# A change to a kernel

A Trainium2 kernel in Tile for eight cores. Each change is traced through the code before it is run; then its result is given, and at the end why.

## The inputs

From the reference program:

~~~python
D_MODEL = 2048
BATCH = 1
SEQ = 256
DEPTH = 2
EPS = 1e-6
D_FF = 4 * D_MODEL
GLA_HEADS = 4
GLA_DK = 128
GLA_DV = 256
GLA_GATE_RANK = 16
GLA_GATE_TAU = 16.0
GLA_CHUNK = 64
MOBA_HEADS = 8
MOBA_HD = 128
MOBA_BLOCK = 256
MOBA_TOPK = 3
MOBA_Q_CHUNK = 16
FOX_HEADS = 8
FOX_HD = 128
FOX_Q_BLOCK = 128
HGRN_HEADS = 8
HGRN_DK = 128
HGRN_DV = 128
HGRN_CHUNK = 64
EVEN_SIZES = (GLA_HEADS * GLA_DK, GLA_HEADS * GLA_DK, GLA_HEADS * GLA_DV, GLA_HEADS * GLA_DV, GLA_GATE_RANK,
              MOBA_HEADS * MOBA_HD, MOBA_HEADS * MOBA_HD, MOBA_HEADS * MOBA_HD)
EVEN_IN = 4 * GLA_HEADS * GLA_DK // 2 + 2 * GLA_HEADS * GLA_DV + GLA_GATE_RANK + 3 * MOBA_HEADS * MOBA_HD
EVEN_MIX = GLA_HEADS * GLA_DV + MOBA_HEADS * MOBA_HD
ODD_SIZES = (FOX_HEADS * FOX_HD, FOX_HEADS * FOX_HD, FOX_HEADS * FOX_HD, FOX_HEADS,
             HGRN_HEADS * HGRN_DK, HGRN_HEADS * HGRN_DK, HGRN_HEADS * HGRN_DV, HGRN_HEADS * HGRN_DV)
N_EVEN = (DEPTH + 1) // 2
N_ODD = DEPTH // 2
def setup_float32(seed: int = 0) -> dict:
    key = jax.random.key(0)
    ks = jax.random.split(key, 24)
    def nrm(k, shape, scale):
        return jax.random.normal(k, shape, F32) * scale
    def gain(k, shape):
        return 1.0 + 0.02 * jax.random.normal(k, shape, F32)
    return {
        "x": nrm(ks[0], (BATCH, SEQ, D_MODEL), 1.0),
        "ev_norm_mix": gain(ks[1], (N_EVEN, D_MODEL)),
        "ev_w_in": nrm(ks[2], (N_EVEN, D_MODEL, EVEN_IN), D_MODEL ** -0.5),
        "ev_gla_gate_w2": nrm(ks[3], (N_EVEN, GLA_GATE_RANK, GLA_HEADS * GLA_DK), GLA_GATE_RANK ** -0.5),
        "ev_gla_gate_b": nrm(ks[4], (N_EVEN, GLA_HEADS * GLA_DK), 0.1),
        "ev_gla_out_norm": gain(ks[5], (N_EVEN, GLA_DV)),
        "ev_w_out": nrm(ks[6], (N_EVEN, EVEN_MIX, D_MODEL), EVEN_MIX ** -0.5),
        "ev_norm_mlp": gain(ks[7], (N_EVEN, D_MODEL)),
        "ev_w_up": nrm(ks[8], (N_EVEN, D_MODEL, D_FF), D_MODEL ** -0.5),
        "ev_w_down": nrm(ks[9], (N_EVEN, D_FF, D_MODEL), D_FF ** -0.5),
        "od_norm_mix": gain(ks[10], (N_ODD, D_MODEL)),
        "od_w_in": nrm(ks[11], (N_ODD, D_MODEL, ODD_IN), D_MODEL ** -0.5),
        "od_fox_fgate_b": nrm(ks[12], (N_ODD, FOX_HEADS), 0.1),
        "od_hgrn_out_norm": gain(ks[13], (N_ODD, HGRN_DV)),
        "od_w_out": nrm(ks[14], (N_ODD, ODD_MIX, D_MODEL), ODD_MIX ** -0.5),
        "od_norm_mlp": gain(ks[15], (N_ODD, D_MODEL)),
        "od_w_up": nrm(ks[16], (N_ODD, D_MODEL, D_FF), D_MODEL ** -0.5),
        "od_w_down": nrm(ks[17], (N_ODD, D_FF, D_MODEL), D_FF ** -0.5),
        "hgrn_lb_raw": nrm(ks[18], (DEPTH, HGRN_HEADS * HGRN_DK), 0.1),
        "final_norm": gain(ks[19], (D_MODEL,)),
    }
def setup_float32(seed=0):
    import zlib
    import numpy as np
    out = dict(_drawn_inputs(seed))
    spreads = {}
    factors = {'ev_norm_mix': 2.694,
     'ev_gla_gate_b': 2.996,
     'ev_gla_out_norm': 6.095,
     'ev_norm_mlp': 3.018,
     'od_norm_mix': 5.65,
     'od_fox_fgate_b': 40.765,
     'od_hgrn_out_norm': 25.285,
     'od_norm_mlp': 15.767,
     'hgrn_lb_raw': 8.0,
     'final_norm': 24.712}
    for name, (base, spread) in spreads.items():
        noise = np.random.default_rng([zlib.crc32(name.encode()), seed]).standard_normal(out[name].shape)
        drawn = base * np.exp(spread * noise) if base else spread * noise
        out[name] = __import__('jax').numpy.asarray(drawn.astype(out[name].dtype))
    for name, factor in factors.items():
        out[name] = (out[name] * factor).astype(out[name].dtype)
    return out
def setup_inputs():
    return {k: jnp.asarray(v).astype(jnp.bfloat16) for k, v in setup_float32(0).items()}
~~~

## The kernel

This version passes the check below. Parts that the changes do not touch are left out, as marked.

~~~python
import numpy as np
import ml_dtypes
from concourse import mybir, bass
import concourse.tile as tile
BF = mybir.dt.bfloat16
F32 = mybir.dt.float32
AF = mybir.ActivationFunctionType
ALU = mybir.AluOpType
AX = mybir.AxisListType
RG = [list(range(8))]
NEG = -1.0e30
SC = 128.0 ** -0.5
def input_shard_spec():
    a = ("core_a", "core_b", "hbm")
    h = ("core_a", "core_b")
    return {
        "ev_gla_gate_w2": (None, None, h),
        "ev_gla_gate_b": (None, h),
        "ev_gla_out_norm": (None, "hbm"),
        "ev_w_out": (None, None, a),
        "ev_norm_mlp": (None, a),
        "ev_w_up": (None, None, a),
# ... lines 23 to 32 left out
def _tables():
    T = 128
    i = np.arange(T)
    s, t = i[:, None], i[None, :]
    W = np.zeros((T, 9, T), np.float32)
    M = np.zeros((T, 8, T), np.float32)
# ... lines 39 to 47 left out
    U = (s <= t).astype(np.float32)
# ... lines 49 to 59 left out
def kernel(tc, ins, outs):
# ... lines 61 to 73 left out
    ):
        K = Kern(tc, nc, ins, out, wp, cp, sp, pp, pid)
        K.consts(identf_d, identb_d, bfc_d, slopes_d)
        K.run()
class Kern:
    def __init__(self, tc, nc, ins, out, wp, cp, sp, pp, pid):
        self.tc, self.nc, self.ins, self.out = tc, nc, ins, out
        self.wp, self.cp, self.sp, self.pp, self.pid = wp, cp, sp, pp, pid
        self.wdmas = []
        self.depth = 3
    def acc(self, name, dt=F32, n=512):
        return self.pp.tile([128, n], dt, name=name, tag="acc", bufs=4)
    def big(self, name):
        return self.pp.tile([128, 512], F32, name=name, tag="big", bufs=2)
    def misc(self, name, dt=F32, n=512):
        return self.pp.tile([128, n], dt, name=name, tag="misc", bufs=2)
    def consts(self, identf_d, identb_d, bfc_d, slopes_d):
        nc, cp, sp, ins = self.nc, self.cp, self.sp, self.ins
        self.x = []
        for h in range(2):
            t = sp.tile([128, 2048], BF, name="xh", tag=f"part{h}")
            self.x.append(t)
        nc.sync.dma_start(out=self.x[0][:], in_=ins["x"][0, 0:128, :])
        self.identb = cp.tile([128, 128], BF, name="identb")
        nc.sync.dma_start(out=self.identb[:], in_=identb_d[:, :])
        g16 = cp.tile([16, 128], BF, name="g16")
        nc.scalar.dma_start(out=g16[:], in_=ins["ev_norm_mix"][0].rearrange("(k p) -> k p", p=128))
        nc.scalar.preload_act_table_set("natural_log_exp_and_others")
        self.identf = cp.tile([128, 128], F32, name="identf")
        nc.scalar.dma_start(out=self.identf[:], in_=identf_d[:, :])
        self.onesf = cp.tile([128, 128], F32, name="onesf")
        nc.vector.memset(self.onesf[:], 1.0)
        self.onesb = cp.tile([128, 128], BF, name="onesb")
        nc.vector.memset(self.onesb[:], 1.0)
        self.eps = cp.tile([128, 1], F32, name="eps")
        nc.vector.memset(self.eps[:], 1e-6)
        self.one = cp.tile([128, 1], F32, name="one")
# ... lines 111 to 114 left out
    def warm(self, n):
        ps = self.big("warm")
        for i in range(n):
            self.nc.tensor.matmul(ps[:, 0:128], lhsT=self.onesb[:], rhs=self.onesb[:], start=True, stop=True)
    def x_gain(self):
        nc, cp = self.nc, self.cp
        pg = self.misc("pg16", BF, 1024)
        nc.tensor.transpose(pg[:, 0:16], self.g16[:], self.identb[0:16, 0:16])
        self.g0 = cp.tile([128, 16], F32, name="g0")
        nc.vector.tensor_copy(self.g0[:], pg[:, 0:16])
    def x_prep(self, half):
        nc, sp = self.nc, self.sp
        x = self.x[half]
        e = sp.tile([128, 8, 258], BF, name="hall", tag=f"hall{half}", bufs=1)
        for i in range(2):
            ps = self.acc("pxt", BF, 1024)
            for k in range(8):
                c = (i * 8 + k) * 128
                nc.tensor.transpose(ps[:, k * 128 : k * 128 + 128], x[:, c : c + 128], self.identb[:])
            n = 4 if i == 0 else 2
            nc.vector.tensor_tensor(
                e[:, 4 * i : 4 * i + n, 0:256].rearrange("p r (j t) -> p r j t", j=2),
                ps[:, 0 : n * 256].rearrange("p (r j t) -> p r j t", r=n, j=2),
                self.g0[:, 8 * i : 8 * i + 2 * n].rearrange("p (r j) -> p r j", j=2).unsqueeze(3).to_broadcast([128, n, 2, 128]),
                ALU.mult,
            )
            for k in range(2 * n, 8):
                nc.scalar.activation(e[:, 4 * i + k // 2, (k % 2) * 128 : (k % 2) * 128 + 128], ps[:, k * 128 : k * 128 + 128], AF.Copy, scale=self.g0[:, 8 * i + k : 8 * i + k + 1])
        sq = sp.tile([128, 2048], BF, name="xsq", tag=f"yall{half}0", bufs=1)
        ss = sp.tile([128, 1], F32, name="ss", tag="ss", bufs=4)
        nc.scalar.activation(sq[:], x[:], AF.Square, accum_out=ss[:])
        self.e[half] = e
        self.ss0[half] = ss
    def h_init(self, half):
        nc, sp = self.nc, self.sp
        hh = sp.tile([128, 2, 128], F32, name="h0", tag=f"h0{half}", bufs=1)
        px = self.misc("px", BF, 1024)
        for j in range(2):
            nc.tensor.transpose(px[:, j * 128 : j * 128 + 128], self.xin[:, half, j * 128 : j * 128 + 128], self.identb[:])
        nc.vector.tensor_copy(hh[:], px[:, 0:256].rearrange("p (a t) -> p a t", a=2))
        self.h[half] = hh
    def loads2(self):
        nc, cp, ins = self.nc, self.cp, self.ins
        self.w2 = cp.tile([17, 128], BF, name="w2")
        nc.gpsimd.dma_start(out=self.w2[0:16, :], in_=ins["ev_gla_gate_w2"][0])
        nc.gpsimd.dma_start(out=self.w2[16:17, :], in_=ins["ev_gla_gate_b"][0:1, :])
        self.gn = cp.tile([128, 2], BF, name="gn")
        nc.gpsimd.dma_start(out=self.gn[:, 0:1], in_=ins["ev_gla_out_norm"][0].rearrange("(p o) -> p o", o=1))
        nc.gpsimd.dma_start(out=self.gn[:, 1:2], in_=ins["od_hgrn_out_norm"][0].rearrange("(p o) -> p o", o=1))
        self.gains = cp.tile([128, 3, 2], BF, name="gains")
        for i, n in enumerate(["ev_norm_mlp", "od_norm_mix", "od_norm_mlp"]):
            nc.gpsimd.dma_start(out=self.gains[:, i, :], in_=ins[n][0].rearrange("(j p) -> p j", p=128))
        self.fb0 = cp.tile([128, 1], BF, name="fb")
        nc.gpsimd.dma_start(out=self.fb0[:], in_=ins["od_fox_fgate_b"][0:1, 0:1].to_broadcast([128, 1]))
        self.lr = cp.tile([128, 2], BF, name="lr")
        nc.gpsimd.dma_start(out=self.lr[:], in_=ins["hgrn_lb_raw"].rearrange("r p -> p r"))
    def small1(self):
        nc, cp = self.nc, self.cp
        self.gnf = cp.tile([128, 2], F32, name="gnf")
        self.after(nc.gpsimd.tensor_copy(self.gnf[:], self.gn[:]))
        self.gsel = cp.tile([128, 2], F32, name="gsel")
        nc.gpsimd.tensor_scalar(self.gsel[:], self.slope[:, 1:3], self.gnf[:, 0:1], None, ALU.mult)
        gf = cp.tile([128, 3, 2], F32, name="gf")
        nc.gpsimd.tensor_copy(gf[:], self.gains[:])
        for i in range(3):
            self.gf.append(gf[:, i, :])
    def small2(self):
        nc, cp = self.nc, self.cp
        self.alibi = cp.tile([128, 256], F32, name="alibi")
        nc.gpsimd.tensor_scalar(self.alibi[:], self.rel, self.slope[:, 0:1], None, ALU.mult)
        nc.gpsimd.tensor_tensor(self.alibi[:], self.alibi[:], self.neg, ALU.add)
    def small3(self):
        nc, cp, ins, lr = self.nc, self.cp, self.ins, self.lr
        self.fb = cp.tile([128, 1], F32, name="fbf")
        self.after(nc.gpsimd.tensor_copy(self.fb[:], self.fb0[:]))
        lf = cp.tile([128, 2], F32, name="lrf")
        self.after(nc.gpsimd.tensor_copy(lf[:], lr[:]))
        mx = cp.tile([128, 1], F32, name="lmx")
        nc.vector.tensor_tensor(mx[:], lf[:, 0:1], lf[:, 1:2], ALU.max)
        d = cp.tile([128, 2], F32, name="ld")
        nc.gpsimd.tensor_scalar(d[:], lf[:], mx[:], None, ALU.subtract)
        le = cp.tile([128, 2], F32, name="le")
        lsum = cp.tile([128, 1], F32, name="lsum")
        nc.scalar.activation(le[:], d[:], AF.Exp, accum_out=lsum[:])
        ll = cp.tile([128, 1], F32, name="lls")
        nc.scalar.activation(ll[:], lsum[:], AF.Ln)
        t = cp.tile([128, 1], F32, name="lt")
        nc.gpsimd.tensor_tensor(t[:], d[:, 1:2], ll[:], ALU.subtract)
        self.lb = cp.tile([128, 1], F32, name="lb")
        nc.scalar.activation(self.lb[:], t[:], AF.Exp)
        self.omlb = cp.tile([128, 1], F32, name="omlb")
        nc.gpsimd.tensor_scalar(self.omlb[:], self.lb[:], -1.0, 1.0, ALU.mult, ALU.add)
    def wdma(self, dst, src):
        i = self.nc.sync.dma_start(out=dst, in_=src)
        if len(self.wdmas) >= 12:
            self.tc.add_manual_dep(i.ins, self.wdmas[-self.depth].ins.name, mybir.DependencyInfo(mybir.DependencyClass.Sync, mybir.DependencyReason.DATA), reason="pace weight loads")
        self.wdmas.append(i)
        return i
    def blk(self, name, wv, off, n, slot, parts=2, dt=BF):
        t = self.wp.tile([128, 16, n], dt, name=name, tag="in" + str(slot))
        per = 16 // parts
        for c in range(parts):
            self.wdma(t[:, c * per : (c + 1) * per, :], wv[:, c * per : (c + 1) * per, bass.ds(off, n)])
        return t
    def load_tables(self, which):
        cp = self.cp
        if which == 0:
            self.Wt = cp.tile([128, 1152], BF, name="tabW")
            self.nc.scalar.dma_start(out=self.Wt[:], in_=self.bfc_d[:, 0:1152])
            self.W = self.Wt[:, :]
        elif which == 1:
            self.Mt = cp.tile([128, 1024], BF, name="tabM")
            self.wdma(self.Mt[:], self.bfc_d[:, 1152:2176])
            self.M = self.Mt[:, :]
        else:
            tb = cp.tile([128, 768], BF, name="tabR")
# ... lines 231 to 234 left out
    def load_even_in(self):
# ... lines 236 to 238 left out
        L = {}
        L["gk"] = self.blk("ev_gk", wv, 512 + h * 128, 128, 0)
        self.nc.sync.dma_start(out=self.x[1][:], in_=self.ins["x"][0, 128:256, :])
        self.slope = self.cp.tile([128, 3], F32, name="slope")
# ... lines 243 to 248 left out
        L["gg"] = self.blk("ev_gg", wv, 2048 + pid * 128, 128, 2)
        L["mk"] = self.blk("ev_mk", wv, 4112 + pid * 128, 128, 3)
        self.load_tables(2)
        self.xin = self.cp.tile([128, 2, 256], BF, name="xin")
        self.wdma(self.xin[:], self.ins["x"][0][:, bass.ds(pid * 256, 256)].rearrange("(h t) f -> t h f", t=128))
        L["mq"] = self.blk("ev_mq", wv, 3088 + pid * 128, 128, 4)
        L["mv"] = self.blk("ev_mv", wv, 5136 + pid * 128, 128, 5)
        return L
    def load_odd_in(self):
        w, pid = self.ins["od_w_in"][0], self.pid
        wv = w.rearrange("(k p) f -> p k f", p=128)
        L = {}
# ... lines 261 to 265 left out
        L["ff"] = self.blk("od_ff", wv, 3072 + pid, 1, "r", 1)
        L["fk"] = self.blk("od_fk", wv, 1024 + pid * 128, 128, 4)
        L["fq"] = self.blk("od_fq", wv, pid * 128, 128, 5)
        L["fv"] = self.blk("od_fv", wv, 2048 + pid * 128, 128, "v")
        return L
    def load_out(self, name, w):
        wv = w.rearrange("(k p) f -> p k f", p=128)
        t = self.wp.tile([128, 16, 256], BF, name=name, tag="wout")
        for c in range(2):
            self.wdma(t[:, 8 * c : 8 * c + 8, :], wv[:, 8 * c : 8 * c + 8, :])
        return t
    def load_up(self, name, w):
        wv = w.rearrange("(k p) f -> p k f", p=128)
        res = []
        for c in range(4):
            t = self.wp.tile([128, 16, 256], BF, name=f"{name}{c}", tag=f"U{c}")
            for d in range(2):
                self.wdma(t[:, 8 * d : 8 * d + 8, :], wv[:, 8 * d : 8 * d + 8, c * 256 : c * 256 + 256])
            res.append(t)
        return res
    def load_dn(self, name, w):
        wv = w.rearrange("(k p) f -> p k f", p=128)
        res = []
        for c in range(4):
            t = self.wp.tile([128, 8, 512], BF, name=f"{name}{c}", tag=f"D{c}")
            for d in range(2):
                self.wdma(t[:, 4 * d : 4 * d + 4, :], wv[:, 4 * d : 4 * d + 4, c * 512 : c * 512 + 512])
            res.append(t)
        return res
    def allgather(self, src, dst, stream):
        tc = self.tc
        with tc.collective(replica_groups=RG, shared_outs=[dst], sems=1, stream=stream) as cc:
            (r,) = cc.sems
            inc = cc.remote_dma_broadcast_einops(dst, src, remote_sem=r, repeat="R p f -> S p R f")
            cc.wait_inc(r, inc, acquire=[dst], expected_ns=None)
    def alltoall(self, src, dst, stream):
        tc = self.tc
        with tc.collective(replica_groups=RG, shared_outs=[dst], sems=1, stream=stream) as cc:
            (r,) = cc.sems
            inc = cc.remote_dma_broadcast_einops(dst, src, remote_sem=r, rearrange="R p S f -> S p R f")
            cc.wait_inc(r, inc, acquire=[dst], expected_ns=None)
    def send_a(self, h, gi, half):
        nc, sp = self.nc, self.sp
        m = sp.tile([128, 258], BF, name="hmsg", tag=f"hmsg{half}", bufs=2)
        sq = sp.tile([128, 2, 128], BF, name="hsq", tag="hsq")
        nc.scalar.activation(sq[:], h[:], AF.Square)
        for j in range(2):
            nc.vector.tensor_scalar(m[:, j * 128 : (j + 1) * 128], h[:, j, :], self.gf[gi][:, j : j + 1], None, ALU.mult)
        self.pm[half] = (m, sq)
    def send_b(self, half):
        nc, sp = self.nc, self.sp
        m, sq = self.pm[half]
        ps = self.misc("hss")
        for j in range(2):
            nc.tensor.matmul(ps[:, j : j + 1], lhsT=sq[:, j, :], rhs=self.onesb[:, 0:1], start=True, stop=True)
        nc.vector.tensor_copy(m[:, 256:258], ps[:, 0:2])
        e = sp.tile([128, 8, 258], BF, name="hall", tag=f"hall{half}", bufs=1)
        self.allgather(m[:], e[:], f"h{half}")
        self.e[half] = e
    def rstd_col(self, e, ss=None):
        nc, sp = self.nc, self.sp
        if ss is None:
            ss = sp.tile([128, 1], F32, name="ss", tag="ss", bufs=4)
            nc.vector.tensor_reduce(ss[:], e[:, :, 256:258], AX.XY, ALU.add)
        l = sp.tile([128, 1], F32, name="lss", tag="lss", bufs=4)
        nc.scalar.activation(l[:], ss[:], AF.Ln, bias=self.eps[:], scale=1.0 / 2048)
        r = sp.tile([128, 1], F32, name="rstd", tag="rstd", bufs=4)
        nc.scalar.activation(r[:], l[:], AF.Exp, scale=-0.5)
        return r
    def bcast(self, col, name):
        nc, sp = self.nc, self.sp
        d = sp.tile([128, 128], F32, name="diag", tag="diag")
        nc.vector.tensor_scalar(d[:], self.identf[:], col[:], None, ALU.mult)
        ps = self.misc("bcps")
        nc.tensor.matmul(ps[:, 0:128], lhsT=self.onesf[:], rhs=d[:], start=True, stop=True)
        b = sp.tile([128, 128], F32, name=name, tag=name, bufs=2)
        nc.scalar.copy(b[:], ps[:, 0:128])
        return b
    def n_k(self, e, k):
        return e[:, k // 2, (k % 2) * 128 : (k % 2) * 128 + 128]
    def mmT(self, w, half):
        ps = self.acc("pT")
        for k in range(16):
            self.nc.tensor.matmul(ps[:, 0:128], lhsT=w[:, k, :], rhs=self.n_k(self.e[half], k), start=k == 0, stop=k == 15)
        return ps
    def mmtok(self, w, n, half):
        ps = self.acc("pk")
        for k in range(16):
            self.nc.tensor.matmul(ps[:, 0:n], lhsT=self.n_k(self.e[half], k), rhs=w[:, k, :], start=k == 0, stop=k == 15)
        return ps
    def evT(self, ps, half, name, dt=BF):
        t = self.sp.tile([128, 128], dt, name=name, tag=f"{name}{half}")
        i = self.nc.vector.tensor_tensor(t[:], ps[:, 0:128], self.rbc[half][:], ALU.mult)
        self.st[half][name] = t[:]
        return i
    def after(self, i):
        self.tc.add_manual_dep(i.ins, self.mark.ins.name, mybir.DependencyInfo(mybir.DependencyClass.Sync, mybir.DependencyReason.DATA), reason="later")
    def projT(self, w, half, name, dt=BF):
        self.evT(self.mmT(w, half), half, name, dt)
    def evtok(self, ps, n, half, name, dt=BF):
        t = self.sp.tile([128, n], dt, name=name, tag=f"{name}{half}")
        self.nc.scalar.activation(t[:], ps[:, 0:n], AF.Copy, scale=self.rcol[half][:])
        self.st[half][name] = t[:]
    def projtok(self, w, n, half, name, dt=BF):
        self.evtok(self.mmtok(w, n, half), n, half, name, dt)
    def la_E(self, half, lg, gscale):
        self.la_L(half, lg)
        self.la_X(half, gscale)
    def la_L(self, half, lg):
        nc, sp = self.nc, self.sp
        hi = sp.tile([128, 128], BF, name="lghi", tag="lghi")
        nc.vector.tensor_copy(hi[:], lg)
        lo = sp.tile([128, 128], BF, name="lglo", tag="lglo")
        nc.vector.tensor_tensor(lo[:], lg, hi[:], ALU.subtract)
        self.st[half]["hl"] = (hi, lo)
    def la_X(self, half, gscale):
        nc, sp = self.nc, self.sp
        hi, lo = self.st[half]["hl"]
        E = sp.tile([128, 8, 128], BF, name="E", tag="E", bufs=2)
        W = self.W
        for b in range(2):
            ps = self.big("psE")
            if b == 0:
                segs = [(0, 512, W[:, 0:512])]
            else:
                lv = 7 if half == 0 else 8
                segs = [(0, 384, W[:, 512:896]), (384, 128, W[:, lv * 128 : lv * 128 + 128])]
            for o, n, w in segs:
                nc.tensor.matmul(ps[:, o : o + n], lhsT=hi[:], rhs=w, start=True, stop=False)
                nc.tensor.matmul(ps[:, o : o + n], lhsT=lo[:], rhs=w, start=False, stop=True)
            nc.scalar.activation(E[:, 4 * b : 4 * b + 4, :], ps[:].rearrange("p (a t) -> p a t", a=4), AF.Exp, scale=gscale)
        self.st[half]["E"] = E
    def la_S(self, half, qT, kT, scale):
        nc, sp, E = self.nc, self.sp, self.st[half]["E"]
        QZ = sp.tile([128, 8, 128], BF, name="QZ", tag="QZ")
        KZ = sp.tile([128, 8, 128], BF, name="KZ", tag="KZ", bufs=2)
        nq, nk = (7, 8) if half == 0 else (8, 7)
        for a, b in ((0, 4), (4, 8)):
            bq, bk = min(b, nq), min(b, nk)
            nc.vector.tensor_tensor(QZ[:, a:bq, :], E[:, a:bq, :], qT.unsqueeze(1).to_broadcast([128, bq - a, 128]), ALU.mult)
            nc.vector.tensor_tensor(KZ[:, a:bk, :], E[:, a:bk, :], kT.unsqueeze(1).to_broadcast([128, bk - a, 128]), ALU.mult)
        P = sp.tile([128, 8, 128], BF, name="P", tag="P", bufs=2)
        for b in range(2):
            ps = self.big("psS")
            for i in range(4):
                l = 4 * b + i
                lhs, rhs = (KZ[:, l, :], QZ[:, l, :]) if l < 7 else (kT, qT)
                nc.tensor.matmul(ps[:, i * 128 : i * 128 + 128], lhsT=lhs, rhs=rhs, start=True, stop=True)
            nc.vector.scalar_tensor_tensor(
                P[:, 4 * b : 4 * b + 4, :].rearrange("p a t -> p (a t)"), ps[:], scale, self.M[:, 512 * b : 512 * b + 512], ALU.mult, ALU.mult
            )
        st = self.st[half]
        st["terms"] = [(half, P[:, i, :]) for i in range(8)]
        st["KZ"], st["QZ"] = KZ, QZ
    def la_C(self, scale):
        nc, sp, st = self.nc, self.sp, self.st[1]
        ps = self.big("psC")
        nc.tensor.matmul(ps[:, 0:128], lhsT=self.st[0]["KZ"][:, 7, :], rhs=st["QZ"][:, 7, :], start=True, stop=True)
        Pc = sp.tile([128, 128], BF, name="Pc", tag="Pc")
        nc.vector.tensor_scalar(Pc[:], ps[:, 0:128], scale, None, ALU.mult)
        st["terms"].append((0, Pc[:]))
    def la_O(self, half, vname, ne):
        nc, sp, st = self.nc, self.sp, self.st[half]
        po = self.misc("po")
        terms = st["terms"]
        for e in range(ne):
            for i, (hv, p) in enumerate(terms):
                nc.tensor.matmul(po[:, e * 128 : e * 128 + 128], lhsT=self.st[hv][vname][:, e * 128 : e * 128 + 128], rhs=p, start=i == 0, stop=i == len(terms) - 1)
        n = ne * 128
        sq = sp.tile([128, n], BF, name="osq", tag="osq")
        nc.scalar.activation(sq[:], po[:, 0:n], AF.Square)
        o = sp.tile([128, n], F32, name="osb", tag=f"osb{half}")
        nc.vector.tensor_copy(o[:], po[:, 0:n])
        st["oq"] = (o, sq)
    def la_N(self, half, ne):
        nc, sp, st = self.nc, self.sp, self.st[half]
        o, sq = st["oq"]
        n = ne * 128
        ps = self.big("oss")
        for e in range(ne):
            nc.tensor.matmul(ps[:, 0:128], lhsT=self.onesb[:], rhs=sq[:, e * 128 : e * 128 + 128], start=e == 0, stop=e == ne - 1)
        l = sp.tile([128, 128], F32, name="ol", tag="ol")
        nc.scalar.activation(l[:], ps[:, 0:128], AF.Ln, bias=self.eps[:], scale=1.0 / n)
        r = sp.tile([128, 128], F32, name="or_", tag=f"or{half}")
        nc.scalar.activation(r[:], l[:], AF.Exp, scale=-0.5)
        if ne == 2:
            t0 = sp.tile([128, 128], F32, name="og0", tag="og0")
            nc.vector.tensor_scalar(t0[:], o[:, 0:128], self.gsel[:, 0:1], None, ALU.mult)
            t1 = sp.tile([128, 128], F32, name="og1", tag="og1")
            nc.vector.scalar_tensor_tensor(t1[:], o[:, 128:256], self.gsel[:, 1:2], t0[:], ALU.mult, ALU.add)
            t2 = sp.tile([128, 128], F32, name="on", tag=f"on{half}")
            nc.vector.tensor_tensor(t2[:], t1[:], r[:], ALU.mult)
        else:
            t2 = sp.tile([128, 128], F32, name="on", tag=f"on{half}")
            nc.vector.scalar_tensor_tensor(t2[:], o[:], self.gnf[:, 1:2], r[:], ALU.mult, ALU.mult)
        st["on"] = t2
    def send_y(self, half, kind, y):
        e = self.sp.tile([128, 8, 128], BF, name="yall", tag=f"yall{half}{kind}", bufs=1)
        self.allgather(y, e[:], f"y{half}{kind}")
        self.st[half][f"y{kind}"] = e
    def ytile(self, half, kind):
        return self.sp.tile([128, 128], BF, name="ymsg", tag=f"ymsg{half}{kind}", bufs=1)
    def sa_S(self, half, q, k, bias, extra):
        nc, sp, st = self.nc, self.sp, self.st[half]
        n = 128 * (half + 1)
        ps = self.misc("psA")
        for s in range(half + 1):
            mm = [(st[q], self.st[s][k])] + [(l, r) for (c, l, r) in extra if c == s]
            for i, (l, r) in enumerate(mm):
                nc.tensor.matmul(ps[:, s * 128 : s * 128 + 128], lhsT=l, rhs=r, start=i == 0, stop=i == len(mm) - 1)
        S = sp.tile([128, 256], F32, name="S", tag="S")
        nc.vector.scalar_tensor_tensor(S[:, 0:n], ps[:, 0:n], SC, bias[:, 256 - n : 256], ALU.mult, ALU.add)
        mx = sp.tile([128, 1], F32, name="mx", tag="mx")
        nc.vector.tensor_reduce(mx[:], S[:, 0:n], AX.X, ALU.max, negate=True)
        Pm = sp.tile([128, 256], BF, name="Pm", tag="Pm")
        sm = sp.tile([128, 1], F32, name="sm", tag="sm")
        nc.scalar.activation(Pm[:, 0:n], S[:, 0:n], AF.Exp, bias=mx[:], accum_out=sm[:])
        rc = sp.tile([128, 1], F32, name="rc", tag="rc")
        nc.vector.reciprocal(rc[:], sm[:])
        Pn = sp.tile([128, 256], BF, name="Pn", tag=f"Pn{half}")
        nc.vector.tensor_scalar(Pn[:, 0:n], Pm[:, 0:n], rc[:], None, ALU.mult)
        st["Pn"] = Pn
    def sa_T(self, half):
        nc, sp, st = self.nc, self.sp, self.st[half]
        n = 128 * (half + 1)
        pt = self.misc("ptr", BF, 1024)
        for s in range(half + 1):
            nc.tensor.transpose(pt[:, s * 128 : s * 128 + 128], st["Pn"][:, s * 128 : s * 128 + 128], self.identb[:])
        PT = sp.tile([128, 256], BF, name="PT", tag=f"PT{half}")
        nc.scalar.copy(PT[:, 0:n], pt[:, 0:n])
        st["PT"] = PT
    def sa_O(self, half, v, kind):
        nc, sp, st = self.nc, self.sp, self.st[half]
        po = self.misc("pav")
        for s in range(half + 1):
            nc.tensor.matmul(po[:, 0:128], lhsT=self.st[s][v], rhs=st["PT"][:, s * 128 : s * 128 + 128], start=s == 0, stop=s == half)
        y = self.ytile(half, kind)
        nc.scalar.copy(y[:], po[:, 0:128])
        self.send_y(half, kind, y[:])
    def sigmoid(self, x, n, name):
        nc, sp = self.nc, self.sp
        e = sp.tile([128, n], F32, name=name + "e", tag="sge")
        nc.scalar.activation(e[:], x, AF.Exp, scale=-1.0)
        l = sp.tile([128, n], F32, name=name + "l", tag="sgl")
        nc.scalar.activation(l[:], e[:], AF.Ln, bias=self.one[:])
        s = sp.tile([128, n], F32, name=name + "s", tag=name + "s")
        nc.scalar.activation(s[:], l[:], AF.Exp, scale=-1.0)
        return s
    def sig(self, x, name):
        c = self.sp.tile([128, 128], F32, name="sgc", tag="sgc")
        self.nc.vector.tensor_scalar(c[:], x, -40.0, None, ALU.max)
        return self.sigmoid(c[:], 128, name)
    def silu(self, x, name, dt=BF):
        s = self.sig(x, name)
        o = self.sp.tile([128, 128], dt, name=name + "o", tag=name + "o")
        self.nc.vector.tensor_tensor(o[:], s[:], x, ALU.mult)
        return o
    def logsig(self, src, shape, name):
        nc, sp = self.nc, self.sp
        a = sp.tile(shape, F32, name=name + "a", tag=name + "a")
        nc.scalar.activation(a[:], src, AF.Abs)
        e = sp.tile(shape, F32, name=name + "e", tag=name + "e")
        nc.scalar.activation(e[:], a[:], AF.Exp, scale=-1.0)
        l = sp.tile(shape, F32, name=name + "l", tag=name + "l")
        nc.scalar.activation(l[:], e[:], AF.Ln, bias=self.one[:])
        g = sp.tile(shape, F32, name=name + "g", tag=name + "g", bufs=2)
        nc.vector.scalar_tensor_tensor(g[:], src, 0.0, l[:], ALU.min, ALU.subtract)
        return g
    def gate(self, half):
        nc, sp, st = self.nc, self.sp, self.st[half]
        pg = self.misc("pglr", BF, 1024)
        nc.tensor.transpose(pg[0:16, 0:128], st["glr"], self.identb[:])
        gl = sp.tile([17, 128], BF, name="glrT", tag="glrT", bufs=2)
        nc.vector.memset(gl[:], 1.0)
        nc.vector.tensor_copy(gl[0:16, :], pg[0:16, 0:128])
        st["glT"] = gl
    def gate2(self, half):
        nc, sp, st = self.nc, self.sp, self.st[half]
        gl = st["glT"]
        pz = self.misc("pz")
        nc.tensor.matmul(pz[:, 0:128], lhsT=gl[:], rhs=self.w2[:], start=True, stop=True)
        st["lg"] = self.logsig(pz[:, 0:128], [128, 128], "gz")
    def gated_y(self, half, sg, kind):
        y = self.ytile(half, kind)
        self.nc.vector.tensor_tensor(y[:], self.st[half]["on"][:], sg, ALU.mult)
        self.send_y(half, kind, y[:])
    def norm_in(self, half, ss=None):
        self.rcol[half] = self.rstd_col(self.e[half], ss)
        self.rbc[half] = self.bcast(self.rcol[half], "rbc")
    def even_mix(self, L, wout, wup):
# ... lines 556 to 568 left out
        self.projtok(L["glr"], 16, 1, "glr")
        self.projT(L["gq"], 0, "gq")
        self.gate(0)
        self.gate(1)
        self.projT(L["gq"], 1, "gq")
        self.gate2(0)
        self.gate2(1)
        self.projtok(L["v"], 256, 0, "v")
        self.la_E(0, st[0]["lg"][:], 1.0 / 16.0)
        self.projtok(L["v"], 256, 1, "v")
        self.small1()
        self.projT(L["gg"], 0, "gg")
        self.la_E(1, st[1]["lg"][:], 1.0 / 16.0)
        self.la_S(0, st[0]["gq"], st[0]["gk"], SC)
        sg0 = self.silu(st[0]["gg"], "sg0", F32)
        self.projT(L["mk"], 0, "mk")
        self.small2()
        self.la_O(0, "v", 2)
        self.projT(L["mq"], 0, "mq")
        self.la_N(0, 2)
        self.gated_y(0, sg0[:], 0)
        self.sa_S(0, "mq", "mk", self.alibi, [])
        self.projtok(L["mv"], 128, 0, "mv")
        self.projT(L["mk"], 1, "mk")
        self.sa_T(0)
        self.projT(L["mq"], 1, "mq")
        self.sa_O(0, "mv", 1)
        self.la_S(1, st[1]["gq"], st[1]["gk"], SC)
        self.h_init(0)
        self.h_init(1)
        self.sa_S(1, "mq", "mk", self.alibi, [])
        self.out_k(0, wout, 0, 0)
        self.projT(L["gg"], 1, "gg")
        sg1 = self.silu(st[1]["gg"], "sg1", F32)
        self.out_k(0, wout, 1, 1)
        self.out_h(0, 1)
        self.projtok(L["mv"], 128, 1, "mv")
        self.send_b(0)
        self.la_C(SC)
        self.sa_T(1)
        self.la_O(1, "v", 2)
        self.sa_O(1, "mv", 1)
        self.la_N(1, 2)
        self.gated_y(1, sg1[:], 0)
        self.up_group(0, wup[0], 0)
        self.up_group(0, wup[1], 1)
        self.out_k(1, wout, 0, 1)
        self.out_k(1, wout, 1, 0)
        self.out_h(1, 1)
        self.up_group(0, wup[2], 2)
        self.send_b(1)
        self.up_group(0, wup[3], 3)
    def hf_chain(self, half):
        nc, sp, st = self.nc, self.sp, self.st[half]
        s = self.sig(st["hf"], "hs")
        f = sp.tile([128, 128], F32, name="ff", tag="ff")
        nc.vector.tensor_scalar(f[:], s[:], self.omlb[:], self.lb[:], ALU.mult, ALU.add)
        k = sp.tile([128, 128], BF, name="hk", tag=f"hk{half}")
        nc.vector.tensor_scalar(k[:], f[:], -1.0, 1.0, ALU.mult, ALU.add)
        lf = sp.tile([128, 128], F32, name="lf", tag=f"lf{half}")
        nc.scalar.activation(lf[:], f[:], AF.Ln)
        st["hk"], st["lf"] = k[:], lf
    def hgrn_T(self, half):
        plt = self.misc("plt")
        self.nc.tensor.transpose(plt[:, 0:128], self.st[half]["lf"][:], self.identf[:])
        self.la_L(half, plt[:, 0:128])
    def hgrn_E(self, half):
        self.la_X(half, 1.0)
    def fox_c(self, half):
        nc, sp, st = self.nc, self.sp, self.st[half]
        fl = sp.tile([128, 1], F32, name="fl", tag="fl")
        nc.scalar.activation(fl[:], st["ff"], AF.Identity, bias=self.fb[:])
        ng = self.logsig(fl[:], [128, 1], "fz")
        ngs = sp.tile([128, 1], F32, name="fngs", tag="fngs")
        nc.vector.tensor_scalar(ngs[:], ng[:], -(128.0 ** 0.5), None, ALU.mult)
        hi = sp.tile([128, 128], BF, name="fhi", tag=f"fhi{half}")
        nc.vector.tensor_scalar(hi[:], self.onesf[:], ngs[:], None, ALU.mult)
        lo = sp.tile([128, 128], BF, name="flo", tag=f"flo{half}")
        nc.vector.scalar_tensor_tensor(lo[:], self.onesf[:], ngs[:], hi[:], ALU.mult, ALU.subtract)
        st["fx"] = (hi, lo)
    def fox_S(self, half):
        ex = []
        for s_ in range(half + 1):
            for p in range(s_ + 1):
                rhs = self.U if p == s_ else self.onesb[:]
                for w in self.st[p]["fx"]:
                    ex.append((s_, w[:], rhs))
        self.sa_S(half, "fq", "fk", self.neg, ex)
    def odd_mix(self, L, wout, wup):
        st = self.st
        p0 = self.mmT(L["hf"], 0)
        p1 = self.mmT(L["hq"], 0)
        self.norm_in(0)
        self.evT(p0, 0, "hf", F32)
        self.hf_chain(0)
        self.evT(p1, 0, "hq", F32)
        hq0 = self.silu(st[0]["hq"], "sq0")
        self.projtok(L["hi"], 128, 0, "hi")
        self.down_red(1, 2)
        self.projT(L["hg"], 0, "hg", F32)
        self.projtok(L["ff"], 1, 0, "ff", F32)
        self.hgrn_T(0)
        self.projT(L["fk"], 0, "fk")
        self.send_b(1)
        self.hgrn_E(0)
        self.fox_c(0)
        hg0 = self.silu(st[0]["hg"], "sg0", F32)
        self.projT(L["fq"], 0, "fq")
        self.projtok(L["fv"], 128, 0, "fv")
        self.la_S(0, hq0[:], st[0]["hk"], 1.0)
        self.fox_S(0)
        p0 = self.mmT(L["hf"], 1)
        self.la_O(0, "hi", 1)
        p1 = self.mmT(L["hq"], 1)
        self.sa_T(0)
        self.norm_in(1)
        self.sa_O(0, "fv", 0)
        self.la_N(0, 1)
        self.gated_y(0, hg0[:], 1)
        self.evT(p0, 1, "hf", F32)
        self.hf_chain(1)
        self.evT(p1, 1, "hq", F32)
        hq1 = self.silu(st[1]["hq"], "sq1")
        self.projtok(L["hi"], 128, 1, "hi")
        self.projT(L["hg"], 1, "hg", F32)
        self.projtok(L["ff"], 1, 1, "ff", F32)
        self.hgrn_T(1)
        self.out_k(0, wout, 0, 0)
        self.projT(L["fk"], 1, "fk")
        self.fox_c(1)
        self.out_k(0, wout, 1, 1)
        self.out_h(0, 3)
        self.hgrn_E(1)
        hg1 = self.silu(st[1]["hg"], "sg1", F32)
        self.projT(L["fq"], 1, "fq")
        self.send_b(0)
        self.la_S(1, hq1[:], st[1]["hk"], 1.0)
        self.projtok(L["fv"], 128, 1, "fv")
        self.la_C(1.0)
        self.la_O(1, "hi", 1)
        self.fox_S(1)
        self.la_N(1, 1)
        self.gated_y(1, hg1[:], 1)
        self.up_group(0, wup[0], 0)
        self.sa_T(1)
        self.up_group(0, wup[1], 1)
        self.sa_O(1, "fv", 0)
        self.up_group(0, wup[2], 2)
        self.up_group(0, wup[3], 3)
    def out_k(self, half, wout, n, kind):
        if n == 0:
            self.po[half] = [self.acc("pout0"), self.acc("pout1")]
        ps = self.po[half]
        e = self.st[half][f"y{kind}"]
        for j in range(2):
            for r in range(8):
                self.nc.tensor.matmul(ps[j][:, 0:128], lhsT=wout[:, kind * 8 + r, j * 128 : j * 128 + 128], rhs=e[:, r, :], start=n == 0 and r == 0, stop=n == 1 and r == 7)
    def out_h(self, half, gi):
        nc, sp = self.nc, self.sp
        h2 = sp.tile([128, 2, 128], F32, name="h2", tag=f"h2{half}", bufs=1)
        for j in range(2):
            self.mark = nc.vector.tensor_tensor(h2[:, j, :], self.po[half][j][:, 0:128], self.h[half][:, j, :], ALU.add)
        self.h[half] = h2
        self.send_a(h2, gi, half)
    def up_group(self, half, w, c):
        nc, sp = self.nc, self.sp
        if c == 0:
            self.a[half] = sp.tile([128, 8, 128], BF, name="act", tag=f"act{half}", bufs=1)
        a = self.a[half]
        ps = self.acc("pup")
        for i in range(2):
            for k in range(16):
                nc.tensor.matmul(ps[:, i * 128 : i * 128 + 128], lhsT=w[:, k, i * 128 : i * 128 + 128], rhs=self.n_k(self.e[half], k), start=k == 0, stop=k == 15)
        r = sp.tile([128, 256], F32, name="rl", tag="rl", bufs=2)
        nc.scalar.activation(r[:], ps[:, 0:256], AF.Relu)
        nc.vector.tensor_tensor(a[:, c * 2 : c * 2 + 2, :].rearrange("p a t -> p (a t)"), r[:], r[:], ALU.mult)
    def part(self, half, c, ps):
        nc, sp = self.nc, self.sp
        if c == 0:
            self.pt[half] = sp.tile([128, 8, 256], BF, name="part", tag=f"part{half}", bufs=1)
        dst = self.pt[half][:, 2 * c : 2 * c + 2, :].rearrange("p a t -> p (a t)")
        if c % 2 == 0:
            nc.scalar.copy(dst, ps[:])
        else:
            nc.vector.tensor_copy(dst, ps[:])
        if c == 3:
            rv = sp.tile([128, 8, 256], BF, name="recv", tag=f"yall{half}0", bufs=1)
            self.alltoall(self.pt[half][:], rv[:], f"d{half}")
            self.rv[half] = rv
    def down_T(self, half, wdn, c):
        ps = self.acc("pdn")
        for i in range(4):
            for k in range(8):
                self.nc.tensor.matmul(ps[:, i * 128 : i * 128 + 128], lhsT=wdn[c][:, k, i * 128 : i * 128 + 128], rhs=self.a[half][:, k, :], start=k == 0, stop=k == 7)
        self.part(half, c, ps)
    def down_prep(self, half):
        nc, sp = self.nc, self.sp
        rcol = self.rstd_col(self.e[half])
        rbc = self.bcast(rcol, "rbc2")
        r2 = sp.tile([128, 128], F32, name="r2", tag=f"r2{half}")
        nc.vector.tensor_tensor(r2[:], rbc[:], rbc[:], ALU.mult)
        self.r2[half] = r2
    def down_red(self, half, gi):
        nc, sp = self.nc, self.sp
        rv = self.rv[half]
        t = sp.tile([128, 2, 128], F32, name="dt", tag="dt")
        tf = t[:].rearrange("p a t -> p (a t)")
        s4 = sp.tile([128, 4, 64], F32, name="red4", tag="QZ")
        nc.gpsimd.tensor_tensor(s4[:], rv[:, 0:4, 192:256], rv[:, 4:8, 192:256], ALU.add)
        s2 = sp.tile([128, 2, 64], F32, name="red2", tag="S")
        nc.gpsimd.tensor_tensor(s2[:], s4[:, 0:2, :], s4[:, 2:4, :], ALU.add)
        nc.gpsimd.tensor_tensor(tf[:, 192:256], s2[:, 0, :], s2[:, 1, :], ALU.add)
        nc.vector.tensor_reduce(tf[:, 0:192], rv[:, :, 0:192].rearrange("p r f -> p f r"), AX.X, ALU.add)
        nc.vector.tensor_tensor(t[:], t[:], self.r2[half][:].unsqueeze(1).to_broadcast([128, 2, 128]), ALU.mult)
        h2 = sp.tile([128, 2, 128], F32, name="h3", tag=f"h0{half}", bufs=1)
        nc.vector.tensor_tensor(h2[:], t[:], self.h[half][:], ALU.add)
        self.h[half] = h2
        self.send_a(h2, gi, half)
    def final_prep(self, half):
        nc, sp = self.nc, self.sp
        ht = sp.tile([128, 256], F32, name="htok", tag=f"osb{half}")
        pth = self.misc("pth")
        for j in range(2):
            nc.tensor.transpose(pth[:, j * 128 : j * 128 + 128], self.h[half][:, j, :], self.identf[:])
        nc.scalar.copy(ht[:], pth[:, 0:256])
        rcol = self.rstd_col(self.e[half])
        r2 = sp.tile([128, 1], F32, name="r2c", tag=f"r2c{half}")
        nc.vector.tensor_tensor(r2[:], rcol[:], rcol[:], ALU.mult)
        self.st[half]["ht"], self.st[half]["r2c"] = ht, r2
    def down_tok(self, half, wdn, p, P):
        nc, sp = self.nc, self.sp
        w = 256 // P
        per = 512 // (2 * w)
        if p == 0:
            self.pt[half] = sp.tile([128, P, 8, w], BF, name="partf", tag=f"part{half}", bufs=1)
            self.rv[half] = sp.tile([128, P, 8, w], BF, name="recvf", tag=f"yall{half}0", bufs=1)
        pt = self.pt[half]
        sc = self.st[half]["r2c"][:]
        for g in range(4 // per):
# ... lines 808 to 818 left out
            dst = pt[:, p, 2 * per * g : 2 * per * (g + 1), :].rearrange("p r f -> p (r f)")
            nc.scalar.activation(dst[:, 0:256], ps[:, 0:256], AF.Copy, scale=sc)
            nc.vector.tensor_scalar(dst[:, 256:512], ps[:, 256:512], sc, None, ALU.mult)
        self.alltoall(pt[:, p], self.rv[half][:, p], f"f{half}{p}")
    def final_red(self, half, p, P):
        nc, sp = self.nc, self.sp
        w = 256 // P
        ps = self.misc("predf")
        for r in range(8):
            nc.tensor.matmul(ps[:, 0:w], lhsT=self.identb[:], rhs=self.rv[half][:, p, r, :], start=r == 0, stop=r == 7)
        hf = sp.tile([128, 128], F32, name="hfin", tag="sgl" if p % 2 else "sge")
        nc.vector.tensor_tensor(hf[:, 0:w], ps[:, 0:w], self.st[half]["ht"][:, p * w : (p + 1) * w], ALU.add)
        m = sp.tile([128, w + 2], BF, name="fmsg", tag=f"hmsg{half}", bufs=2)
        nc.gpsimd.memset(m[:, w : w + 2], 0.0)
        sq = sp.tile([128, 128], BF, name="fsq", tag="osq")
        fs = sp.tile([128, 1], F32, name="fss", tag="fss", bufs=2)
        nc.scalar.activation(sq[:, 0:w], hf[:, 0:w], AF.Square, accum_out=fs[:])
        nc.vector.tensor_tensor(m[:, 0:w], hf[:, 0:w], self.fgain[:, p * w : (p + 1) * w], ALU.mult)
        nc.scalar.copy(m[:, w : w + 1], fs[:])
        if p == 0:
            self.msg[half] = sp.tile([128, P, 8, w + 2], BF, name="hallf", tag=f"hall{half}", bufs=1)
        self.allgather(m[:], self.msg[half][:, p], f"g{half}{p}")
    def final_stat(self, half, p, P):
        nc, sp = self.nc, self.sp
        w = 256 // P
        ss = sp.tile([128, 1], F32, name="ssf", tag=f"ssf{half}", bufs=2)
        nc.vector.tensor_reduce(ss[:], self.msg[half][:, p, :, w : w + 2], AX.XY, ALU.add)
        if p < P - 1:
            b = sp.tile([128, 1], F32, name="ssg", tag=f"ssg{half}", bufs=2)
            nc.vector.tensor_scalar(b[:], ss[:], 1.0 / 2048, self.eps[:] if p == 0 else self.fst[half][:], ALU.mult, ALU.add)
            ss = b
        else:
            self.fb_[half] = self.fst[half]
        self.fst[half] = ss
    def final_out(self, half, P):
        nc, sp = self.nc, self.sp
        w = 256 // P
        l = sp.tile([128, 1], F32, name="lss", tag="lss", bufs=4)
        nc.scalar.activation(l[:], self.fst[half][:], AF.Ln, bias=self.fb_[half][:], scale=1.0 / 2048)
        rf = sp.tile([128, 1], F32, name="rstd", tag="rstd", bufs=4)
        nc.scalar.activation(rf[:], l[:], AF.Exp, scale=-0.5)
        ob = sp.tile([128, 8, 256], BF, name="ob", tag=f"part{half}", bufs=1)
        src = self.msg[half][:, :, :, 0:w].rearrange("p c r w -> p r c w")
        dst = ob[:].rearrange("p r (c w) -> p r c w", c=P)
        nc.scalar.activation(dst[:, 6:8], src[:, 6:8], AF.Copy, scale=rf[:])
        for q in range(2):
            r = slice(4 * q, 6 if q else 4)
            nc.vector.tensor_scalar(dst[:, r], src[:, r], rf[:], None, ALU.mult)
            r = slice(4 * q, 4 * q + 4)
            eng = nc.sync if q == 0 else nc.scalar
            eng.dma_start(out=self.out[0, half * 128 : half * 128 + 128, 1024 * q : 1024 * q + 1024], in_=ob[:, r, :].rearrange("p r f -> p (r f)"))
    def run(self):
        nc, cp, ins = self.nc, self.cp, self.ins
        self.h, self.e, self.a, self.pt, self.rv = {}, {}, {}, {}, {}
        self.rcol, self.rbc, self.ss0, self.r2, self.pm, self.po = {}, {}, {}, {}, {}, {}
        self.msg, self.fst, self.fb_ = {}, {}, {}
        self.st = [{}, {}]
        Lin = self.load_even_in()
        self.loads2()
        wout = self.load_out("ev_out", ins["ev_w_out"][0])
        self.depth = 2
        wup = self.load_up("ev_up", ins["ev_w_up"][0])
        self.depth = 3
        wdn = self.load_dn("ev_dn", ins["ev_w_down"][0])
        with self.tc.manual_schedule(engines={mybir.EngineType.PE}):
            self.even_mix(Lin, wout, wup)
        with self.tc.manual_schedule(engines={mybir.EngineType.PE, mybir.EngineType.DVE, mybir.EngineType.Activation}):
            self.down_prep(0)
            self.up_group(1, wup[0], 0)
            self.down_prep(1)
            self.up_group(1, wup[1], 1)
            for c in range(4):
                self.down_T(0, wdn, c)
            self.small3()
            self.up_group(1, wup[2], 2)
            self.up_group(1, wup[3], 3)
            self.down_red(0, 2)
            self.down_T(1, wdn, 0)
            self.down_T(1, wdn, 1)
            self.send_b(0)
            self.down_T(1, wdn, 2)
            self.down_T(1, wdn, 3)
        with self.tc.manual_schedule(engines={mybir.EngineType.PE}):
            Lin = self.load_odd_in()
            wout = self.load_out("od_out", ins["od_w_out"][0])
            wup = self.load_up("od_up", ins["od_w_up"][0])
            self.depth = 3
            wdn = self.load_dn("od_dn", ins["od_w_down"][0])
            self.fgain = cp.tile([128, 256], BF, name="fg")
            nc.sync.dma_start(out=self.fgain[:], in_=ins["final_norm"][:].unsqueeze(0).to_broadcast([128, 256]))
            self.st = [{}, {}]
            self.odd_mix(Lin, wout, wup)
        with self.tc.manual_schedule(engines={mybir.EngineType.PE, mybir.EngineType.DVE, mybir.EngineType.Activation}):
            self.final_prep(0)
            self.out_k(1, wout, 0, 1)
            self.out_k(1, wout, 1, 0)
            self.out_h(1, 3)
            self.down_tok(0, wdn, 0, 2)
            self.send_b(1)
            self.down_tok(0, wdn, 1, 2)
            self.up_group(1, wup[0], 0)
            self.final_red(0, 0, 2)
            self.up_group(1, wup[1], 1)
            self.final_prep(1)
            self.up_group(1, wup[2], 2)
            self.up_group(1, wup[3], 3)
            self.final_red(0, 1, 2)
            self.final_stat(0, 0, 2)
            self.down_tok(1, wdn, 0, 4)
            self.down_tok(1, wdn, 1, 4)
            self.final_stat(0, 1, 2)
            self.final_out(0, 2)
            self.down_tok(1, wdn, 2, 4)
            self.final_red(1, 0, 4)
            self.down_tok(1, wdn, 3, 4)
            self.final_red(1, 1, 4)
            self.final_red(1, 2, 4)
            self.final_stat(1, 0, 4)
            self.final_stat(1, 1, 4)
            self.final_red(1, 3, 4)
            self.final_stat(1, 2, 4)
            self.final_stat(1, 3, 4)
            self.final_out(1, 4)
~~~

## The check

Each version is built for the chip and then run in the instruction-level simulator with its race detector on. The run must end, and the outputs must be finite and agree with the reference within bounds. A version can fail by a data race, a semaphore race, a deadlock, NaN or inf, wrong values, a read of memory that it has not written, or a refusal by the build. The simulator fills memory that was never written with NaN and refuses most reads of bytes that still belong to an earlier tile. Tile gives a tile its slot at its first write; tiles of one tag take their slots in the order in which the code first writes them, while other ready work may be reordered; a deadlock over slots is found when the kernel is built.

## Change 1, to the kernel above

~~~diff
--- before.py
+++ after.py
@@ -151,7 +151,7 @@
         px = self.misc("px", BF, 1024)
         for j in range(2):
             nc.tensor.transpose(px[:, j * 128 : j * 128 + 128], self.xin[:, half, j * 128 : j * 128 + 128], self.identb[:])
-        nc.vector.tensor_copy(hh[:], px[:, 0:256].rearrange("p (a t) -> p a t", a=2))
+        nc.scalar.copy(hh[:], px[:, 0:256].rearrange("p (a t) -> p a t", a=2))
         self.h[half] = hh
     def loads2(self):
         nc, cp, ins = self.nc, self.cp, self.ins
@@ -434,8 +434,13 @@
         n = ne * 128
         sq = sp.tile([128, n], BF, name="osq", tag="osq")
         nc.scalar.activation(sq[:], po[:, 0:n], AF.Square)
-        o = sp.tile([128, n], F32, name="osb", tag=f"osb{half}")
-        nc.vector.tensor_copy(o[:], po[:, 0:n])
+        o = sp.tile([128, 128], F32, name="osb", tag=f"osb{half}")
+        if ne == 2:
+            t0 = sp.tile([128, 128], F32, name="og0", tag="og0")
+            nc.scalar.activation(t0[:], po[:, 0:128], AF.Copy, scale=self.gsel[:, 0:1])
+            nc.vector.scalar_tensor_tensor(o[:], po[:, 128:256], self.gsel[:, 1:2], t0[:], ALU.mult, ALU.add)
+        else:
+            nc.scalar.activation(o[:], po[:, 0:128], AF.Copy, scale=self.gnf[:, 1:2])
         st["oq"] = (o, sq)
     def la_N(self, half, ne):
         nc, sp, st = self.nc, self.sp, self.st[half]
@@ -448,16 +453,8 @@
         nc.scalar.activation(l[:], ps[:, 0:128], AF.Ln, bias=self.eps[:], scale=1.0 / n)
         r = sp.tile([128, 128], F32, name="or_", tag=f"or{half}")
         nc.scalar.activation(r[:], l[:], AF.Exp, scale=-0.5)
-        if ne == 2:
-            t0 = sp.tile([128, 128], F32, name="og0", tag="og0")
-            nc.vector.tensor_scalar(t0[:], o[:, 0:128], self.gsel[:, 0:1], None, ALU.mult)
-            t1 = sp.tile([128, 128], F32, name="og1", tag="og1")
-            nc.vector.scalar_tensor_tensor(t1[:], o[:, 128:256], self.gsel[:, 1:2], t0[:], ALU.mult, ALU.add)
-            t2 = sp.tile([128, 128], F32, name="on", tag=f"on{half}")
-            nc.vector.tensor_tensor(t2[:], t1[:], r[:], ALU.mult)
-        else:
-            t2 = sp.tile([128, 128], F32, name="on", tag=f"on{half}")
-            nc.vector.scalar_tensor_tensor(t2[:], o[:], self.gnf[:, 1:2], r[:], ALU.mult, ALU.mult)
+        t2 = sp.tile([128, 128], F32, name="on", tag=f"on{half}")
+        nc.vector.tensor_tensor(t2[:], o[:], r[:], ALU.mult)
         st["on"] = t2
     def send_y(self, half, kind, y):
         e = self.sp.tile([128, 8, 128], BF, name="yall", tag=f"yall{half}{kind}", bufs=1)
@@ -596,9 +593,9 @@
         self.la_S(1, st[1]["gq"], st[1]["gk"], SC)
         self.h_init(0)
         self.h_init(1)
-        self.sa_S(1, "mq", "mk", self.alibi, [])
         self.out_k(0, wout, 0, 0)
         self.projT(L["gg"], 1, "gg")
+        self.sa_S(1, "mq", "mk", self.alibi, [])
         sg1 = self.silu(st[1]["gg"], "sg1", F32)
         self.out_k(0, wout, 1, 1)
         self.out_h(0, 1)
@@ -667,8 +664,8 @@
         self.down_red(1, 2)
         self.projT(L["hg"], 0, "hg", F32)
         self.projtok(L["ff"], 1, 0, "ff", F32)
+        self.projT(L["fk"], 0, "fk")
         self.hgrn_T(0)
-        self.projT(L["fk"], 0, "fk")
         self.send_b(1)
         self.hgrn_E(0)
         self.fox_c(0)
@@ -692,13 +689,13 @@
         self.projtok(L["hi"], 128, 1, "hi")
         self.projT(L["hg"], 1, "hg", F32)
         self.projtok(L["ff"], 1, 1, "ff", F32)
+        self.projT(L["fk"], 1, "fk")
         self.hgrn_T(1)
         self.out_k(0, wout, 0, 0)
-        self.projT(L["fk"], 1, "fk")
+        self.hgrn_E(1)
         self.fox_c(1)
         self.out_k(0, wout, 1, 1)
         self.out_h(0, 3)
-        self.hgrn_E(1)
         hg1 = self.silu(st[1]["hg"], "sg1", F32)
         self.projT(L["fq"], 1, "fq")
         self.send_b(0)
@@ -884,18 +881,18 @@
             self.even_mix(Lin, wout, wup)
         with self.tc.manual_schedule(engines={mybir.EngineType.PE, mybir.EngineType.DVE, mybir.EngineType.Activation}):
             self.down_prep(0)
-            self.up_group(1, wup[0], 0)
-            self.down_prep(1)
-            self.up_group(1, wup[1], 1)
             for c in range(4):
                 self.down_T(0, wdn, c)
             self.small3()
+            self.up_group(1, wup[0], 0)
+            self.up_group(1, wup[1], 1)
+            self.down_prep(1)
             self.up_group(1, wup[2], 2)
+            self.down_red(0, 2)
             self.up_group(1, wup[3], 3)
-            self.down_red(0, 2)
+            self.send_b(0)
             self.down_T(1, wdn, 0)
             self.down_T(1, wdn, 1)
-            self.send_b(0)
             self.down_T(1, wdn, 2)
             self.down_T(1, wdn, 3)
         with self.tc.manual_schedule(engines={mybir.EngineType.PE}):
@@ -934,8 +931,8 @@
             self.final_red(1, 1, 4)
             self.final_red(1, 2, 4)
             self.final_stat(1, 0, 4)
+            self.final_red(1, 3, 4)
             self.final_stat(1, 1, 4)
-            self.final_red(1, 3, 4)
             self.final_stat(1, 2, 4)
             self.final_stat(1, 3, 4)
             self.final_out(1, 4)
~~~

### Trace

1. Hunks in order.
 - `h_init`: the PSUM copy of `px` into `hh` (tags `h00`/`h01`) moves from Vector to Scalar.
 - `la_O`: `osb` shrinks to [128,128]. The gain select (`gsel` or `gnf`) is applied while reading `po`; `og0` moves here.
 - `la_N`: the select goes, leaving one multiply of `o` by `r`.
 - `even_mix`: `sa_S(1)` (misc bank, tag `S`) moves after `out_k(0, wout, 0, 0)` and `projT` of `gg`.
 - `odd_mix`, half 0: `projT` of `fk` goes ahead of `hgrn_T(0)`.
 - `odd_mix`, half 1: `fk` goes before `hgrn_T(1)`, and `hgrn_E(1)` before `fox_c(1)`.
 - `run`, middle: `down_T(0, ...)` and `small3` go before the up groups of half 1. `down_prep(1)` follows two of those groups. `down_red(0, 2)` and `send_b(0)` move earlier.
 - `run`, end: `final_red(1, 3, 4)` goes before `final_stat(1, 1, 4)`.

2. `nc.scalar.copy(hh[:], px[:, 0:256]...)` reads 256 bf16 from one PSUM bank at an aligned start and writes F32 SBUF. The Trainium skill's PSUM page permits ScalarE reads of any dtype at element alignment. Output [128,2,128] matches the rearranged input. The two transposes fill columns 0 to 255, exactly what is read. Legal and complete.

3. Does the new `la_O` compute the same value? For `ne == 2`, e = 0 fills `po[:, 0:128]` and e = 1 fills `po[:, 128:256]`, each group with its own start and stop. The first group is finished before the second one's start, so clearing the bank's bits does not hurt its data. Then `t0 = po0*gsel0`, `o = po1*gsel1 + t0`, and `la_N` gives `t2 = o*r`. Before it was `(o1*gsel1 + o0*gsel0)*r`: the same expression. For `ne == 1`, `o = po*gnf1` and `t2 = o*r`, against `(o*gnf1)*r`. The square still reads raw `po` with `n = ne*128`, and `la_N` keeps `scale=1.0 / n`, so the norm is not contaminated by the gain.

4. Operand rules: `scalar_tensor_tensor` has `po[:, 128:256]` as its only PSUM tensor, with `t0` and the pointer scalar in SBUF. `AF.Copy` with a [128,1] F32 scale has the form of `evtok`. Scalar and Vector both read the `po` bank, and the PSUM page warns that even two reads may collide. Here `o` depends on `t0`, itself from Scalar's read of `po`. The remaining pair, the Square against the Vector read, is ordered by Tile's serialising of same-bank access by two engines. No collision is left.

5. Is `gsel` written before its earlier read? `self.small1()` stands before `la_O(0, "v", 2)` and writes `gnf`, then `gsel`, on GpSimd, both in SBUF. Its `after` uses `self.mark`, which must already exist there; the line that first sets it is left out. That edge points to an instruction traced earlier, so it cannot form a cycle with `la_O`. Tile turns the `gsel` read into a wait. The odd layer reads `gnf`, long written.

6. Tag sizes: `osb{half}` is shared with `htok` of [128,256], so the slot stays at the larger size; `og1` vanishes. Space does not grow. `htok` is first written in `final_prep`, after the last `la_N` read of that half.

7. `sa_S(1)` moved in `even_mix`: `mk` and `mq` of half 1 are projected earlier, and `mk` of half 0 too. `sa_T(1)`, which reads `Pn`, still follows. Misc order stays px, px, psA, because `out_k` and `projT` take `acc` banks. For `acc`: two banks go to `po[0]`, one to `gg`, within four. PE now meets `out_k(0, ..., 0)` first; that waits for `gated_y(0)`'s gather, which comes from instructions traced earlier. `mq` of half 0 and its `sa_O(0)` are likewise earlier, so no loop.

8. Odd layer. `hgrn_T` needs `lf` from `hf_chain`, earlier in both halves; `projT` of `fk` needs `rbc`, from `norm_in`. `hgrn_E(1)` needs `hl`, written by `hgrn_T(1)` two lines before. Tag `E` has two buffers: E(0) is read by `la_S(0)` far earlier, E(1) by `la_S(1)` later. Tag `big`: `psE` twice, each drained by its Exp. The two `po[0]` banks stay open across `hgrn_E(1)`, but that uses a different tag, and distinct live tiles do not share a bank. `fox_c(1)` still precedes `fox_S(1)`.

9. Middle block, with PE, Vector and Scalar in code order. `down_prep(0)` reads `e[0]` and makes `r2[0]`. `down_T(0, c)` for c = 0..3 reads `a[0]`, whose eight columns come from four even-layer up groups. It takes one `acc` bank each; `part` drains c = 0, 2 on Scalar and 1, 3 on Vector by its printed branch, and c = 3 sends stream `d0`. Then `up_group(1, 0)` reuses the bank of c = 0. Drains appear on their engines in the order of the matmuls, so a bank never waits for a later instruction.

10. Does `small3` block Vector ahead of the up groups? `mx` waits for GpSimd's `lf`, which waits for `mark`, last set by `out_h(1, 1)` in the even layer. GpSimd's `d`, Scalar's `le`/`ll`, GpSimd's `t` and Scalar's `lb` chain forward. No edge returns from a later up group.

11. `down_red(0, 2)` before `up_group(1, wup[3], 3)`: it needs `rv[0]` from `d0`, `r2[0]`, and `h[0]`. Every core has sent `d0` before its own `down_red`, so peers do not wait in a ring. GpSimd's `s4` takes tag `QZ`, last read by `la_S(1)`/`la_C`; `s2` takes `S`, last read in `sa_S(1)`. All precede.

12. `send_b(0)` earlier: it writes a new `hall0` (one buffer) by remote broadcast. Readers of the old one are the four half-0 up groups and `down_prep(0)`, all traced before. The groups still to run read `self.e[1]`, and `down_T(1, ...)` reads `a[1]`. Peer safety rests on `shared_outs=[dst]` with its readiness handshake, and no release depends on a later PE instruction. `pm[0]` was set by `down_red(0)`'s `send_a`. `down_prep(1)` still makes `r2[1]` before `down_red(1, 2)` in `odd_mix`, and reads `e[1]` before `send_b(1)` replaces it.

13. End block: `fmsg` uses `hmsg1` with two buffers: p = 0, 1, 2, 3 alternate between the two slots. p = 3 needs the `g11` send done, not `final_stat(1, 1)`. `sgl`/`sge`, `fss` and `predf` are consumed inside each `final_red`. The stats keep order 0, 1, 2, 3, so `fst` chains as before: p = 0 adds `eps`, p = 1 and 2 add the previous value, p = 3 leaves `fb_`. `final_stat(1, 1)` reads slice p = 1 of `msg`, gathered on its own stream; p = 3 writes another slice.

14. Weighing: no suspicion survived. The riskiest new access is the early gather into `hall0` by `send_b(0)`; it is closed by `down_prep(0)` and the half-0 up groups preceding it, and by `shared_outs=[dst]`. Next is the Vector read of `po` beside Scalar's, closed by the dependence on `t0` and bank tracking. A slot cycle remains a small risk because the pool defaults are left out. The forecast is a pass.

Verdict before the run: it passes the check (chance of passing: 90 in 100).

### Result

The version passed the check.

## Why change 1 passed

A near version deadlocked:

~~~text
concourse.bass_interp.DeadlockException: Deadlock detected!
Tile recv_1285 (needed by I-1287, InstRemoteDMABroadcastHostgenTriggerAnt from kernel.py::303) is waiting for a slot of tag 'yall00' of pool 'sp' (bufs=1); all of that tag's slots are held by yall_639.
Tile hall_1089 (needed by I-1091, InstRemoteDMABroadcastHostgenTriggerAnt from kernel.py::297) is waiting for a slot of tag 'hall1' of pool 'sp' (bufs=1); all of that tag's slots are held by hall_267.
Tile osb_605 (needed by I-608, InstTensorScalarPtr from kernel.py::441) is waiting for a slot of tag 'og0' of pool 'sp' (bufs=1); all of that tag's slots are held by og0_606.
[cut]
~~~

From that version to this one:

~~~diff
--- before.py
+++ after.py
@@ -435,5 +435,5 @@
         sq = sp.tile([128, n], BF, name="osq", tag="osq")
         nc.scalar.activation(sq[:], po[:, 0:n], AF.Square)
-        o = sp.tile([128, 128], F32, name="osb", tag=f"og{half}")
+        o = sp.tile([128, 128], F32, name="osb", tag=f"osb{half}")
         if ne == 2:
             t0 = sp.tile([128, 128], F32, name="og0", tag="og0")
~~~

The place most likely to break is the new pair of tiles in `la_O`. `t0` is written by the Scalar copy, then read by the instruction that first writes `o`: `nc.vector.scalar_tensor_tensor(o[:], po[:, 128:256], self.gsel[:, 1:2], t0[:], ...)`. Both must hold slots at that moment. The passing lines give them different tags: `tag=f"osb{half}"` and `tag="og0"`.

The near version gave `o` the tag `f"og{half}"`, which for half 0 is `og0`. Its message reads: osb_605, needed by I-608, waits for tag `og0` (bufs=1), held by og0_606. `t0` takes the only slot at its first write and is released only after all its accessors. The last of these is the very instruction that needs the slot for `o`. For half 1 the tag would be `og1`, with no clash. The waits on `yall00` and `hall1` are likely consequences; the message does not link them.

The deciding rule, slots given at first write and shared within a tag, comes from the stated check; bufs=1 comes from the message. In the kernel before the change, `osb{half}`, `og0` and `og1` were already distinct tags for either half. In the passing version `la_N` only reads `o` into `on{half}`, so `osb{half}` is freed after it.

The trace in hindsight. One detail of step 12 is false, without effect on the verdict: it speaks of up groups "still to run" after `send_b(0)`, but in the changed code all four up groups of half 1 stand before it, and only the `down_T(1, ...)` calls follow in that block. Step 6 came nearest: it listed `osb{half}` and the vanished `og1`, but never asked whether `t0` and `o`, live together in one instruction, have separate slots. That was the decisive risk, and step 14 ranked the gather into `hall0` above it. Steps 3 and 4 showed the arithmetic and operands sound. Step 5 rested on the left-out line that first sets `self.mark`; step 12's "readiness handshake" was a guess about `shared_outs`. The pass settles step 14's doubt about a slot cycle for this build; the po bank order on a chip was not run.

To carry over. When a change moves or retags tiles so that one instruction reads one tile and first writes another, expand each f-string tag for every half and check that the two do not share a tag with a single slot.
